# A change to a kernel

A Trainium2 kernel in raw Bass. Each change is traced through the code before it is run; then its result is given, and at the end why.

## The inputs

From the reference program:

~~~python
D_MODEL = 1024
BATCH = 1
SEQ = 256
DEPTH = 2
DEC_BATCH = 8
DEC_SEQ = 1
PAST_LEN = 2048
PAGE_SIZE = 128
PLE_DIM = 256
EPS = 1e-6
ROPE_BASE = 10000.0
CONV_DIM = 512
CONV_WIDTH = 31
CONV_STATE = CONV_WIDTH - 1
RET_HEADS = 4
RET_DK = 128
RET_DV = 256
RET_CHUNK = 128
MLA_HEADS = 8
MLA_Q_LORA = 384
MLA_KV_LORA = 256
MLA_NOPE = 64
MLA_ROPE = 32
MLA_V = 64
MLA_QK = MLA_NOPE + MLA_ROPE
MLA_QBLOCK = 128
D_FF = -(-8 * D_MODEL // (3 * 256)) * 256
IN_SIZES = (2 * CONV_DIM, RET_HEADS * RET_DK, RET_HEADS * RET_DK, RET_HEADS * RET_DV, RET_HEADS * RET_DV,
            MLA_Q_LORA, MLA_KV_LORA, MLA_ROPE, 3 * D_MODEL)
IN_DIM = sum(IN_SIZES)
kernel_name = 'hybrid_conv_retention_mla_decoder_step'
~~~

## The kernel

This version passes the check below. Parts that the changes do not touch are left out, as marked.

~~~python
from contextlib import ExitStack
import numpy as np
import concourse.bass as bass
from concourse import mybir
F32 = mybir.dt.float32
F32R = mybir.dt.float32r
I32 = mybir.dt.int32
ALU = mybir.AluOpType
ACT = mybir.ActivationFunctionType
AX = mybir.AxisListType
ds = bass.ds
P = 128
DEPTH, D, TP, NB = 2, 1024, 256, 8
T = TP + NB
KT = D // P
# ... lines 16 to 19 left out
HM, NOPE, ROPE, VD = 8, 64, 32, 64
QK = NOPE + ROPE
QL, KVL = 384, 256
PAST, PAGE = 2048, 128
NT = PAST // PAGE
FF = 2816
FT = FF // P
# ... lines 27 to 31 left out
B0, C0 = {}, {}
NBLK = NCHUNK = 0
for _name, _b, _c in STAGES:
    B0[_name], C0[_name] = NBLK, NCHUNK
    NBLK += _b
    NCHUNK += _c
RING = 4
# ... lines 39 to 48 left out
for _name, _w in (("g_mix", KT), ("g_ffn", KT), ("g_ple", KT), ("w_dw", CT * 32), ("b_dw", CT), ("g_cln", CT),
                  ("b_cln", CT), ("g_rgn", KT), ("g_qa", 3), ("g_kva", 2), ("g_qn", 1), ("g_kn", 1)):
    VEC[_name] = _n
# ... lines 52 to 58 stand in the diff
        base = -(-nc.sbuf_base // 32) * 32
        top = [0]
        names = {}
        def at_offset(name, cols, offset, dt=F32, shape=None):
            names[name] = (offset, cols * 4)
            return nc.alloc_sbuf_tensor_at(name, [P] + (shape or [cols]), dt, offset=base + offset)
        def place(name, shape, dt=F32):
            cols = int(np.prod(shape))
            off = top[0]
            top[0] += -(-cols * 4 // 32) * 32
            return at_offset(name, cols, off, dt, list(shape))
        xT = place("xT", [KT, T])
        h_hi = place("h_hi", [KT, T], F32R)
        h_lo = place("h_lo", [KT, T], F32R)
        w_raw = [place(f"w_raw{r}", [8 * P]) for r in range(RING)]
        w_hi = [place(f"w_hi{r}", [8 * P], F32R) for r in range(RING)]
# ... lines 75 to 78 left out
        pages = place("pages", [NB * NT], I32)
# ... lines 80 to 84 left out
        off_ukt = top[0]
        uk_t = place("uk_t", [HM, 256])
        zt = place("zt", [4, T])
# ... lines 88 to 94 stand in the diff
        qt_hi = place("qt_hi", [NB, 2, HM], F32R)
        qt_lo = place("qt_lo", [NB, 2, HM], F32R)
# ... lines 97 to 105 stand in the diff
        gate = place("gate", [KT, T])
        off_s = top[0]
        s_hi = place("s_hi", [KT, T], F32R)
        s_lo = place("s_lo", [KT, T], F32R)
# ... lines 110 to 115 stand in the diff
        o = off_u
# ... lines 117 to 120 left out
        qk = at_offset("qk", KT * T, o, F32, [KT, T]); o += KT * T * 4
# ... lines 122 to 130 left out
        state = [at_offset(f"state{i}", 1024, off_ukt + 4096 * i, F32, [HR, DV]) for i in range(2)]
# ... lines 132 to 143 stand in the diff
        qa_lo = at_offset("qa_lo", 3 * T, off_s + 3 * T * 4, F32R, [3, T])
        ckvT = at_offset("ckvT", 2 * T, off_s + 6 * T * 4, F32, [2, T])
        km = at_offset("km", HM * T, off_s + 8 * T * 4, F32, [HM, T])
# ... lines 147 to 161 stand in the diff
        assert base + total <= nc.sbuf_usable_end, (base, total, end1, end2, a_end, nc.sbuf_usable_end)
        ctx.enter_context(nc.sbuf_tensor("arena", [P, (base + total - nc.sbuf_base) // 4 + 1], F32))
        bank = [ctx.enter_context(nc.psum_tensor(f"bank{i}", [P, 512], F32)) for i in range(8)]
        DMA = 16
        class Sem:
            def __init__(self, name, per=1, credit=0):
                self.s = ctx.enter_context(nc.semaphore(name))
                self.per, self.credit = per, credit
            def at(self, l, n):
                return l * self.per + (n + self.credit)
        settled = {e: Sem(f"settled_{i}") for i, e in enumerate((nc.sync.engine, nc.gpsimd.engine, nc.tensor.engine, nc.vector.engine))}
        def settle(eng):
            eng.sem_inc(settled[eng.engine].s, 1)
# ... lines 175 to 177 left out
            def one(self):
                self.n += 1
                return 1
# ... lines 181 to 184 left out
        ident = tb("ident", P)
        ones = tb("ones", P)
        tables_loaded = Sem("tables_loaded")
        w_loaded = [Sem(f"w_loaded{r}", 16 * ((NBLK - r + RING - 1) // RING)) for r in range(RING)]
        w_split = Sem("w_split", NBLK, 1)
        w_high = Sem("w_high", NBLK)
        w_begun = Sem("w_begun", NBLK)
        chunk_ready = Sem("chunk_ready", NCHUNK)
        chunk_free = Sem("chunk_free", NCHUNK, 4)
        h_high = Sem("h_high", 3 * KT)
        h_low = Sem("h_low", 3 * KT)
        x_sq = Sem("x_sq", 3 * KT)
        x_sum = Sem("x_sum", 3 * KT)
        x_root = Sem("x_root", 3)
        rstd_ready = Sem("rstd_ready", 3)
        NEXP = 4 + 8 + 24 + FT + 8
        exp_ready = Sem("exp_ready", NEXP)
# ... lines 202 to 242 left out
        gn_root = Sem("gn_root", HR)
# ... lines 244 to 250 stand in the diff
        kvq_sum = Sem("kvq_sum", 2)
# ... lines 252 to 256 left out
        own_stored = Sem("own_stored", 32)
# ... lines 258 to 280 left out
        at_o = Sem("at_o", HM)
# ... lines 282 to 288 stand in the diff
        c_kss = Sem("c_kss", NB)
# ... lines 290 to 308 left out
        t_lat = Sem("t_lat", NB)
        t_fin = Sem("t_fin", NB)
        uvs_ready = Sem("uvs_ready")
        uvs_copied = Sem("uvs_copied")
        mla_high = Sem("mla_high")
        mla_split = Sem("mla_split")
        mix_done = Sem("mix_done", KT)
        mix_high = Sem("mix_high", KT)
# ... lines 317 to 321 left out
        p_low = Sem("p_low")
# ... lines 323 to 331 stand in the diff
            sp.dma_start(xT[:, :, :], x_in).then_inc(tables_loaded.s, DMA)
            sp.dma_start(vecs[:, :, :], vec_in).then_inc(tables_loaded.s, DMA)
            sp.dma_start(pages[0:1, :], pages_in).then_inc(tables_loaded.s, DMA)
            sp.wait_ge(tables_loaded.s, 4 * DMA)
            with sp.Fori(0, DEPTH) as l:
# ... lines 337 to 340 left out
                def load_blocks(a, b):
                    whole = (b - a) // RING
                    if whole > 0:
                        with sp.Fori(0, whole) as j:
                            for r in range(RING):
                                load_block(j * RING + (a + r), r, j * RING + (a + r - RING + 1))
                    for n in range(a + whole * RING, b):
                        load_block(n, n % RING, n - RING + 1)
                sp.wait_ge(w_split.s, w_split.at(l, 0))
                sp.dma_start(conv_stage[:, :, :, :], conv_in[ds(l, 1)].rearrange("o p c b w -> (o p) c b w"))\
                    .then_inc(conv_state_loaded.s, DMA)
                for r in range(RING):
                    load_block(r, r, 0)
# ... lines 354 to 360 stand in the diff
                def store_state(b, i):
                    sp.wait_ge(st_new.s, st_new.at(l, b + 1))
                    sp.dma_start(ret_sample_out[ds(l * NB + b, 1)].rearrange("o h d e -> d (o h) e"), state[i][:, :, :])\
                        .then_inc(st_stored[i].s, DMA)
# ... lines 365 to 376 left out
                    sp.wait_ge(st_stored[i].s, st_stored[i].at(l, 64))
# ... lines 378 to 402 stand in the diff
            for i in range(2):
                sp.wait_ge(st_stored[i].s, DEPTH * 64)
            sp.wait_ge(x_final.s, 1)
            sp.dma_start(y_out, xT[:, :, :]).then_inc(y_stored.s, DMA)
            sp.wait_ge(y_stored.s, DMA)
        @block.gpsimd
# ... lines 409 to 432 stand in the diff
            pe.wait_ge(tables_loaded.s, 4 * DMA)
# ... lines 434 to 438 left out
            with pe.Fori(0, DEPTH) as l:
# ... lines 440 to 457 left out
                def stream_chunk(stage, m, kt, rhs, wait_k=None):
                    t0 = m * kt
                    chunk(C0[stage] + m, C0[stage] + m,
                          [(B0[stage] + (t0 + k) // 8, B0[stage] + (t0 + k) // 8, (t0 + k) % 8 * P) for k in range(kt)],
                          rhs, wait_k=wait_k)
                h = (h_hi, h_lo)
                s_ = (s_hi, s_lo)
                def token_sums(w):
                    for k in range(KT):
                        pe.wait_ge(x_sq.s, x_sq.at(l, w * KT + k + 1))
                        mm(bank[4][:, 0:T], ones, et[:, k % 4, :], start=k == 0, stop=k == KT - 1).then_inc(x_sum.s, 1)
                def h_there(w):
                    return lambda k: pe.wait_ge(h_low.s, h_low.at(l, w * KT + k + 1))
                pe.wait_ge(chunk_free.s, chunk_free.at(l, 0))
                token_sums(0)
# ... lines 473 to 593 left out
                for step in range(HM + 3):
# ... lines 595 to 599 left out
                    if 0 <= hd < HM:
# ... lines 601 to 603 left out
                        mm(bank[4 + hd % 2][0:QK, 0:T], rot, qm[0:QK, hd, :], start=True, stop=True).then_inc(uq_rot.s, 1)
# ... lines 605 to 611 stand in the diff
                    if step < HM:
# ... lines 613 to 648 left out
                for hd in range(HM):
# ... lines 650 to 658 left out
                    if hd:
                        pe.wait_ge(at_oc.s, at_oc.at(l, hd))
                    r = slice(hd % 2 * VD, hd % 2 * VD + VD)
# ... lines 662 to 675 stand in the diff
                            pe.wait_ge(c_ktc.s, c_ktc.at(l, b + 1))
                        elif tp >= 2:
                            pe.wait_ge(c_lo.s, c_lo.at(l, b * 8 + (tp - 1)))
# ... lines 679 to 685 stand in the diff
                    for tp in range(NT // 2):
                        if tp + 1 < NT // 2:
                            turn_pair(tp + 1)
                        pe.wait_ge(c_lo.s, c_lo.at(l, b * 8 + (tp + 1)))
                        if tp == 0:
# ... lines 691 to 697 stand in the diff
                            ins = mm(o, kpeT[:, t // 4, :], q_pe[i][:, t % 4, :], start=False, stop=True)
                            if t == NT - 1:
# ... lines 700 to 709 left out
                def tail_step(tail, step):
# ... lines 711 to 717 left out
                    else:
                        pe.wait_ge(t_p.s, t_p.at(l, b + 1))
                        pe.wait_ge(t_l.s, t_l.at(l, b + 1))
# ... lines 721 to 738 stand in the diff
                for hd in range(HM):
# ... lines 740 to 744 left out
                with pe.Fori(0, 2) as i:
                    group("gate_c", i, h)
                pe.wait_ge(mla_split.s, mla_split.at(l, 1))
                for m in range(KT):
                    stream_chunk("mla_out", m, 4, (cv_hi, cv_lo))
                with pe.Fori(0, 2) as i:
                    group("w_out", i, s_, lambda k: pe.wait_ge(mix_low.s, mix_low.at(l, k + 1)))
                token_sums(1)
                with pe.Fori(0, 2 * FT // 4) as i:
                    group("ffn_in", i, h, h_there(1))
# ... lines 755 to 763 left out
        def _(act):
            A = act.activation
            def copy(out, in_, **kw):
                return A(out, in_, ACT.Copy, **kw)
            act.sem_inc(v_copied.s, 1)
# ... lines 769 to 774 stand in the diff
                        copy(h_hi[:, k, :], xT[:, k, :], scale=col(gain, k)).then_inc(h_high.s, 1)
                        if k >= 4:
                            act.wait_ge(x_sum.s, x_sum.at(l, w * KT + k - 3))
# ... lines 778 to 807 stand in the diff
                    copy(v_smp[0:NB, ds(i * 512, 512)], bank[6][0:NB, :]).then_inc(v_copied.s, 1)
# ... lines 809 to 821 left out
                for hd in range(HR):
                    act.wait_ge(ret_o.s, ret_o.at(l, hd + 1))
                    copy(oT[:, 2 * hd:2 * hd + 2, 0:TP], bank[6][:, :].rearrange("p (e t) -> p e t", e=2)).then_inc(ret_oc.s, 1)
                    act.wait_ge(ret_st.s, ret_st.at(l, hd + 1))
# ... lines 826 to 831 stand in the diff
                        act.wait_ge(gn_var.s, gn_var.at(l, hd - 1))
                    e = 2 * (hd % 2)
                    A(et[:, e:e + 2, :], oT[:, 2 * hd:2 * hd + 2, :], ACT.Square).then_inc(gn_sq.s, 1)
# ... lines 835 to 853 left out
# ... lines 854 to 866 stand in the diff
                def head_square(k, buf):
                    if k >= 4:
                        act.wait_ge(hn_done.s, hn_done.at(l, k - 3))
                    A(et[0:QK, k % 4, :], buf, ACT.Square).then_inc(hn_sq.s, 1)
                def head_root(k):
# ... lines 872 to 877 stand in the diff
# ... lines 878 to 909 left out
                for hd in range(HM):
# ... lines 911 to 913 left out
                    copy(ap_t[hd % 2][:, :], bank[6][:, 0:3 * P]).then_inc(at_tc.s, 1)
                    act.wait_ge(at_o.s, at_o.at(l, hd + 1))
                    r = slice(hd % 2 * VD, hd % 2 * VD + VD)
# ... lines 917 to 934 stand in the diff
                        act.wait_ge(c_tr.s, c_tr.at(l, b * 8 + (tp + 1)))
                        copy(ct_hi[tp % 2][:, :, :], bank[4 + tp % 2][:, :].rearrange("p (q k) -> p q k", q=4)).then_inc(c_hi.s, 1)
                    high(0)
                    for tp in range(NT // 2):
                        if tp + 1 < NT // 2:
                            high(tp + 1)
                        for u in range(2):
                            t = 2 * tp + u
                            act.wait_ge(c_kn.s, c_kn.at(l, b * NT + (t + 1)))
                            if t == 0:
                                act.wait_ge(c_kss.s, c_kss.at(l, b + 1))
# ... lines 946 to 951 stand in the diff
                            tail_exp(tail)
                def tail_root(b):
                    act.wait_ge(t_tot.s, t_tot.at(l, b + 1))
                    A(kn_r[:, :, :], kn_r[:, :, :], ACT.Sqrt, scale=1.0 / QK, bias=EPS).then_inc(t_root.s, 1)
                def tail_exp(b):
                    act.wait_ge(t_shift.s, t_shift.at(l, b + 1))
# ... lines 958 to 968 stand in the diff
                copy(oM[:, :, TP:T], bank[4][:, 0:4 * NB].rearrange("p (q b) -> p q b", q=4)).then_inc(uvs_copied.s, 1)
                act.wait_ge(uvs_copied.s, uvs_copied.at(l, 1))
# ... lines 971 to 992 stand in the diff
# ... lines 993 to 997 left out
            tt, stt = v.tensor_tensor, v.scalar_tensor_tensor
            def flat(ap):
# ... lines 1000 to 1006 stand in the diff
                def split_x(w, gain):
                    for k in range(KT):
                        v.wait_ge(h_high.s, h_high.at(l, w * KT + k + 1))
                        stt(h_lo[:, k, :], xT[:, k, :], col(gain, k), h_hi[:, k, :].bitcast(F32), ALU.mult, ALU.subtract)\
                            .then_inc(h_low.s, 1)
                    v.wait_ge(x_root.s, x_root.at(l, w + 1))
                    v.reciprocal(rstd[:, :], rstd[:, :]).then_inc(rstd_ready.s, 1)
                    v.wait_ge(rstd_ready.s, rstd_ready.at(l, w + 1))
# ... lines 1015 to 1162 left out
                        v.tensor_scalar(k_mask[i][0:NB, :], k_smp[0:NB, :], tab[0:NB, ds(b + TAB["ident"], 1)], None, ALU.mult)\
# ... lines 1164 to 1285 left out
                def front(b, i, tail):
                    v.wait_ge(c_ksq.s, c_ksq.at(l, b + 1))
                    v.tensor_reduce(sspe[i][:, :], sq[0][:, :, :].rearrange("p h (a r) -> p (h a) r", r=ROPE), AX.X, ALU.add).then_inc(c_kss.s, 1)
                    def low(tp):
                        v.wait_ge(c_hi.s, c_hi.at(l, b * 8 + (tp + 1)))
                        tt(ct_lo[tp % 2][:, :, :], bank[4 + tp % 2][:, :].rearrange("p (q k) -> p q k", q=4),
                           ct_hi[tp % 2][:, :, :].bitcast(F32), ALU.subtract).then_inc(c_lo.s, 1)
                    low(0)
                    for tp in range(NT // 2):
                        if tp + 1 < NT // 2:
                            low(tp + 1)
                        for u in range(2):
                            t = 2 * tp + u
                            v.wait_ge(c_sq.s, c_sq.at(l, b * NT + (t + 1)))
                            v.tensor_reduce(ssq[i][:, t, :], sq[u][:, :, :], AX.X, ALU.add).then_inc(c_ss.s, 1)
                        if tail is not None and tp in (0, 1, 3, 5, 6, 7):
                            tail_step(tail, (0, 1, 3, 5, 6, 7).index(tp))
                def tail_step(tail, step):
# ... lines 1304 to 1309 left out
                    elif step == 1:
                        v.wait_ge(t_root.s, t_root.at(l, b + 1))
# ... lines 1312 to 1318 stand in the diff
                        v.wait_ge(t_mt.s, t_mt.at(l, b + 1))
                        v.tensor_reduce(small[0:HM, 8:9], bank[2][0:HM, 0:P], AX.X, ALU.max).then_inc(dve_step.s, steps.one())
# ... lines 1321 to 1333 left out
                    else:
                        v.wait_ge(t_lat.s, t_lat.at(l, b + 1))
                        tt(small[:, 56:64], bank[2][:, P + 8:P + 16], small[:, 40:48], ALU.add).then_inc(dve_step.s, steps.one())
                        v.wait_ge(dve_step.s, steps.n)
# ... lines 1338 to 1344 stand in the diff
                            ins = tt(lat[:, c, :, ds(b, 1)].rearrange("p h o -> p (h o)"), small[:, 64 + 8 * c:72 + 8 * c], small[:, 56:64], ALU.mult)
                        ins.then_inc(t_fin.s, 1)
# ... lines 1347 to 1355 stand in the diff
                    tail_step((NB - 1, 1), step)
                v.wait_ge(mla_high.s, mla_high.at(l, 1))
                tt(cv_lo[:, 0:4, :], oM[:, :, :], cv_hi[:, 0:4, :].bitcast(F32), ALU.subtract).then_inc(mla_split.s, 1)
                steps_restart()
                v.wait_ge(mla_split.s, mla_split.at(l, 1))
                settle(v)
                gates("gate_c")
# ... lines 1363 to 1439 left out
def kernel(x_prompt, x_sample, p_prompt, p_sample, cache_ckv, cache_kpe, state_ret, state_conv, page_table,
# ... lines 1441 to 1444 left out
    A = np.asarray
# ... lines 1446 to 1454 left out
    def layer_stream(l):
# ... lines 1456 to 1460 left out
        uq = A(w_uq[l]).reshape(3, P, HM, QK).transpose(1, 2, 0, 3).reshape(P, HM, 3 * QK)
# ... lines 1462 to 1489 left out
    n_phys = cache_ckv.shape[1]
    arrays = {
# ... lines 1492 to 1495 left out
        "uv": np.stack([A(w_uv[l]).reshape(2, P, 512).transpose(1, 0, 2) for l in L]),
# ... lines 1497 to 1504 stand in the diff
    }
# ... lines 1506 to 1522 left out
~~~

## The check

Each version is built for the chip and then run in the instruction-level simulator with its race detector on. The run must end, and the outputs must be finite and agree with the reference within bounds. A version can fail by a data race, a semaphore race, a deadlock, NaN or inf, wrong values, a read of memory that it has not written, or a refusal by the build. The simulator fills memory that was never written with NaN and refuses most reads of bytes that still belong to an earlier tile. The race detector takes semaphore waits and drains, with what follows from them, as order. Queue order serves between TensorE's matmuls and transposes, except in the row-tile case below; on another engine it does not order a compute instruction's write after an earlier compute instruction's read, whatever the distance. It also counts as data races, when nothing orders them, two engines on one PSUM bank and 32-partition quadrant, reads included; two matmuls from different row tiles of one tiling mode into one bank and quadrant; and two Pool instructions in which different Q7 cores both read or both write the same 16 partitions, the cores being counted from each operand's start partition. A wait on an engine's compute instruction covers its earlier compute instructions. Most reads of SBUF or PSUM bytes last written under another tensor's name are refused, padding included.

## Change 1, to the kernel above

~~~diff
--- before.py
+++ after.py
@@ -52,7 +52,7 @@
     _n += _w
 NVEC = _n
 GAMMA = [1.0 - 2.0 ** (-5.0 - h) for h in range(HR)]
-def build(nc, x_in, p_in, stream, uk_in, uv_in, ukt_in, vec_in, tab_in, ckv_in, kpe_in, pages_in, state_in, conv_in,
+def build(nc, x_in, p_in, stream, uk_in, uv_in, ukt_in, vec_in, tab_in, cache_in, pages_in, state_in, conv_in,
           y_out, ckv_out, kpe_out, ret_prompt_out, ret_sample_out, conv_prompt_out, conv_sample_out):
     ctx = ExitStack()
     with ctx:
@@ -88,7 +88,6 @@
         et = place("et", [4, T])
         rstd = place("rstd", [T])
         rsb = place("rsb", [2, T])
-        p_raw = place("p_raw", [2, T])
         kpe_own = place("kpe_own", [T])
         ckv_own = place("ckv_own", [2, NB])
         own = place("own", [HM, NB])
@@ -97,9 +96,9 @@
         qpe4 = place("qpe4", [NB, HM])
         lat = place("lat", [2, HM, NB])
         small = place("small", [96])
-        q_hi = [place(f"q_hi{i}", [2, HM], F32R) for i in range(2)]
-        q_lo = [place(f"q_lo{i}", [2, HM], F32R) for i in range(2)]
-        q_pe = [place(f"q_pe{i}", [4, HM]) for i in range(2)]
+        q_hi = [place(f"q_hi{i}", [2, HM], F32R) for i in range(3)]
+        q_lo = [place(f"q_lo{i}", [2, HM], F32R) for i in range(3)]
+        q_pe = [place(f"q_pe{i}", [4, HM]) for i in range(3)]
         off_mix = top[0]
         mix = place("mix", [KT, T])
         off_g = top[0]
@@ -110,6 +109,7 @@
         off_u = top[0]
         a_hi = at_offset("a_hi", FT * T, off_g, F32R, [FT, T])
         a_lo = at_offset("a_lo", FT * T, off_g + FT * T * 4, F32R, [FT, T])
+        p_raw = at_offset("p_raw", 2 * T, -(-(off_g + 2 * FT * T * 4) // 32) * 32, F32, [2, T])
         p_hi = at_offset("p_hi", 2 * T, off_s, F32R, [2, T])
         p_lo = at_offset("p_lo", 2 * T, off_s + 2 * T * 4, F32R, [2, T])
         yconv = at_offset("yconv", CT * T, off_mix, F32, [CT, T])
@@ -132,12 +132,20 @@
         sT = [at_offset(f"sT{i}", 384, off_ukh + 1536 * i, F32, [384]) for i in range(2)]
         k_mask = [at_offset(f"k_mask{i}", 512, off_ukh + 3072 + 2048 * i, F32, [512]) for i in range(2)]
         ret_stage = at_offset("ret_stage", 1024, names["zt"][0], F32, [HR, DV])
-        ckv = [at_offset(f"ckv{i}", NT * KVL, off_u + 16384 * i, F32, [NT, KVL]) for i in range(2)]
-        kpe = [at_offset(f"kpe{i}", NT * ROPE, off_u + 32768 + 2048 * i, F32, [NT, ROPE]) for i in range(2)]
-        o = off_u + 36864
+        KV = KVL + ROPE
+        cache = [at_offset(f"cache{i}", NT * KV, (off_u, off_u + NT * KV * 4, off_g)[i], F32, [NT, KV]) for i in range(3)]
+        o = off_u + 2 * NT * KV * 4
         vm = at_offset("vm", 2 * 512, o, F32, [2, 512])
-        sq = [at_offset(f"sq{i}", 512, o + 2048 * i, F32, [HM, 64]) for i in range(2)]
-        end2 = o + 4096
+        sq = [at_offset(f"sq{i}", 512, names["et"][0] + 2048 * i, F32, [HM, 64]) for i in range(2)]
+        o += 4096
+        ssq = [at_offset(f"ssq{i}", NT * HM, o + 512 * i, F32, [NT, HM]) for i in range(3)]
+        sspe = [at_offset(f"sspe{i}", NT, o + 1536 + 64 * i, F32, [NT]) for i in range(3)]
+        kn_r = at_offset("kn_r", NT * HM, o + 1728, F32, [NT, HM])
+        sc = at_offset("sc", NT * HM, o + 2240, F32, [NT, HM])
+        pr = at_offset("pr", NT * HM, o + 2752, F32, [NT, HM])
+        kpeT = at_offset("kpeT", 512, o - 4096, F32, [4, P])
+        kpe_n = at_offset("kpe_n", 512, o - 2048, F32, [NT, ROPE])
+        end2 = o + 3264
         qm = at_offset("qm", HM * T, off_g, F32, [HM, T])
         sqg = at_offset("sqg", 5 * T, off_g, F32, [5, T])
         qa_hi = at_offset("qa_hi", 3 * T, off_s, F32R, [3, T])
@@ -147,15 +155,8 @@
         ap_s = [at_offset(f"ap_s{i}", 384, off_ukh + 1536 * i, F32, [384]) for i in range(2)]
         ap_t = [at_offset(f"ap_t{i}", 384, off_ukh + 3072 + 1536 * i, F32, [384]) for i in range(2)]
         oM = at_offset("oM", 4 * T, names["zt"][0], F32, [4, T])
-        ct_hi = [at_offset(f"ct_hi{i}", 512, off_s + 4096 * i, F32R, [4, P]) for i in range(2)]
-        ct_lo = [at_offset(f"ct_lo{i}", 512, off_s + 4096 * i + 2048, F32R, [4, P]) for i in range(2)]
-        kpeT = at_offset("kpeT", 512, off_s + 8192, F32, [4, P])
-        o = off_g
-        ssq = [at_offset(f"ssq{i}", NT * HM, o + 512 * i, F32, [NT, HM]) for i in range(2)]
-        sspe = [at_offset(f"sspe{i}", NT, o + 1024 + 64 * i, F32, [NT]) for i in range(2)]
-        kn_r = at_offset("kn_r", NT * HM, o + 1152, F32, [NT, HM])
-        sc = at_offset("sc", NT * HM, o + 1664, F32, [NT, HM])
-        pr = at_offset("pr", NT * HM, o + 2176, F32, [NT, HM])
+        ct_hi = [at_offset(f"ct_hi{i}", 512, off_ukt + 4096 * i, F32R, [4, P]) for i in range(2)]
+        ct_lo = [at_offset(f"ct_lo{i}", 512, off_ukt + 4096 * i + 2048, F32R, [4, P]) for i in range(2)]
         cv_hi, cv_lo = s_hi, s_lo
         a_end = off_g + 2 * FT * T * 4
         total = max(end1, end2, a_end)
@@ -244,7 +245,8 @@
         gn_y = Sem("gn_y", HR)
         gn_high = Sem("gn_high", HR)
         gn_low = Sem("gn_low", HR)
-        mla_w_loaded = Sem("mla_w_loaded", 48)
+        mla_w_loaded = Sem("mla_w_loaded", 32)
+        p_loaded = Sem("p_loaded", 16)
         ukt_loaded = Sem("ukt_loaded", 16)
         kvq_act = Sem("kvq_act", 5)
         qa_low = Sem("qa_low")
@@ -282,7 +284,8 @@
         at_oc = Sem("at_oc", HM)
         uk_high = Sem("uk_high")
         uk_low = Sem("uk_low")
-        ck_loaded = [Sem(f"ck_loaded{i}", 4 * 32 * NT) for i in range(2)]
+        ck_loaded = [Sem(f"ck_loaded{i}", 16 * NT * ((NB - i + 2) // 3)) for i in range(3)]
+        c_kst = Sem("c_kst", NB)
         c_kt = Sem("c_kt", NB)
         c_ktc = Sem("c_ktc", NB)
         c_ksq = Sem("c_ksq", NB)
@@ -323,9 +326,11 @@
         x_final = Sem("x_final")
         dve_step = Sem("dve_step")
         y_stored = Sem("y_stored", 16)
+        SCORES = (6, 7, 3)
         block = ctx.enter_context(nc.Block())
         CUT_RET = (B0["conv_out"] + RING) // RING * RING
         CUT_CACHE = (B0["gate_c"] + RING) // RING * RING
+        CUT_P = B0["ffn_in"] // RING * RING + RING
         @block.sync
         def _(sp):
             sp.dma_start(tab[:, :], tab_in).then_inc(tables_loaded.s, DMA)
@@ -354,7 +359,6 @@
                 load_blocks(RING, CUT_RET)
                 sp.dma_start(uk[:, :, :], uk_in[ds(l, 1)].rearrange("o p c n -> (o p) c n")).then_inc(mla_w_loaded.s, DMA)
                 sp.dma_start(uv[:, :, :], uv_in[ds(l, 1)].rearrange("o p c n -> (o p) c n")).then_inc(mla_w_loaded.s, DMA)
-                sp.dma_start(p_raw[:, :, :], p_in[ds(l, 1)].rearrange("o p c n -> (o p) c n")).then_inc(mla_w_loaded.s, DMA)
                 def load_state(b, i):
                     sp.dma_start(state[i][:, :, :], state_in[ds(l * NB + b, 1)].rearrange("o h d e -> d (o h) e"))\
                         .then_inc(st_loaded[i].s, DMA)
@@ -378,25 +382,32 @@
                 sp.wait_ge(st_o.s, st_o.at(l, NB))
                 sp.dma_start(uk_t[0:NOPE, :, :], ukt_in[ds(l, 1)].rearrange("o p c n -> (o p) c n")).then_inc(ukt_loaded.s, DMA)
                 load_blocks(CUT_RET, CUT_CACHE)
+                n_phys = cache_in.shape[0] // DEPTH
                 def load_cache(b, i):
-                    for t in range(NT):
-                        page = sp.value_load(pages[0:1, ds(b * NT + t, 1)], min_val=0, max_val=ckv_in.shape[0] // DEPTH - 1)
-                        src = page + l * (ckv_in.shape[0] // DEPTH)
-                        sp.dma_start(ckv[i][:, t, :], ckv_in[ds(src, 1)].rearrange("o p c -> (o p) c")).then_inc(ck_loaded[i].s, DMA)
-                        sp.dma_start(kpe[i][:, t, :], kpe_in[ds(src, 1)].rearrange("o p c -> (o p) c")).then_inc(ck_loaded[i].s, DMA)
+                    with sp.Fori(0, NT // 4) as g:
+                        for u in range(4):
+                            page = sp.value_load(pages[0:1, ds(g * 4 + (b * NT + u), 1)], min_val=0, max_val=n_phys - 1)
+                            sp.dma_start(cache[i][:, ds(g * 4 + u, 1), :].rearrange("p t c -> p (t c)"),
+                                         cache_in[ds(page + l * n_phys, 1)].rearrange("o p c -> (o p) c")).then_inc(ck_loaded[i].s, DMA)
                 sp.wait_ge(gn_low.s, gn_low.at(l, HR))
                 sp.wait_ge(gn_high.s, gn_high.at(l, HR))
                 sp.wait_ge(ret_stored.s, ret_stored.at(l, DMA))
                 settle(sp)
-                for i in range(2):
-                    load_cache(i, i)
-                with sp.Fori(0, NB // 2 - 1) as j:
-                    for i in range(2):
-                        sp.wait_ge(t_lat.s, t_lat.at(l, j * 2 + (i + 1)))
-                        sp.wait_ge(c_ksq.s, c_ksq.at(l, j * 2 + (i + 1)))
-                        settle(sp)
-                        load_cache(j * 2 + (i + 2), i)
-                load_blocks(CUT_CACHE, NBLK)
+                load_cache(0, 0)
+                load_cache(1, 1)
+                sp.wait_ge(at_oc.s, at_oc.at(l, HM))
+                sp.wait_ge(own_stored.s, own_stored.at(l, 32))
+                settle(sp)
+                load_cache(2, 2)
+                for b in range(3, NB):
+                    sp.wait_ge(t_lat.s, t_lat.at(l, b - 2))
+                    sp.wait_ge(c_ksq.s, c_ksq.at(l, b - 2))
+                    settle(sp)
+                    load_cache(b, b % 3)
+                load_blocks(CUT_CACHE, CUT_P)
+                sp.wait_ge(t_fin.s, t_fin.at(l, NB))
+                sp.dma_start(p_raw[:, :, :], p_in[ds(l, 1)].rearrange("o p c n -> (o p) c n")).then_inc(p_loaded.s, DMA)
+                load_blocks(CUT_P, NBLK)
             sp.wait_ge(conv_stored.s, DEPTH * 32)
             sp.wait_ge(ret_stored.s, DEPTH * DMA)
             sp.wait_ge(own_stored.s, DEPTH * 32)
@@ -409,24 +420,15 @@
         def _(pool):
             pool.sem_inc(w_split.s, 1)
             with pool.Fori(0, DEPTH) as l:
-                def cut(n, turn, r):
-                    ld = w_loaded[r]
-                    pool.wait_ge(ld.s, turn * DMA + ld.at(l, DMA))
-                    settle(pool)
-                    pool.tensor_copy(w_hi[r][:, :], w_raw[r][:, :]).then_inc(w_high.s, 1)
+                def cut_low(n, r):
                     pool.wait_ge(w_high.s, w_high.at(l, n + 1))
                     pool.tensor_tensor(w_lo[r][:, :], w_raw[r][:, :], w_hi[r][:, :].bitcast(F32), ALU.subtract)\
                         .then_inc(w_split.s, 1)
-                pool.wait_ge(chunk_free.s, chunk_free.at(l, 0))
-                for r in range(RING):
-                    cut(r, 0, r)
-                with pool.Fori(1, NBLK // RING) as j:
+                with pool.Fori(0, NBLK // RING) as j:
                     for r in range(RING):
-                        pool.wait_ge(w_begun.s, w_begun.at(l, j * RING + (r - RING + 2)))
-                        cut(j * RING + r, j, r)
+                        cut_low(j * RING + r, r)
                 for n in range(NBLK // RING * RING, NBLK):
-                    pool.wait_ge(w_begun.s, w_begun.at(l, n - RING + 2))
-                    cut(n, n // RING, n % RING)
+                    cut_low(n, n % RING)
         @block.tensor
         def _(pe):
             mm = pe.matmul
@@ -605,7 +607,7 @@
                     hd = step - 3
                     if hd >= 0:
                         head_sum(hd, bank[6 + hd % 2])
-                pe.wait_ge(mla_w_loaded.s, mla_w_loaded.at(l, 48))
+                pe.wait_ge(mla_w_loaded.s, mla_w_loaded.at(l, 32))
                 pe.wait_ge(q_roped.s, q_roped.at(l, HM))
                 pe.wait_ge(ckv_ready.s, ckv_ready.at(l, 1))
                 for step in range(HM + 2):
@@ -662,14 +664,14 @@
                     mm(bank[7][r, 0:TP], vm[:, 0, hd * VD:hd * VD + VD], ap_t[hd % 2][:, 0:TP], start=True, stop=False)
                     mm(bank[7][r, P:TP], vm[:, 1, hd * VD:hd * VD + VD], ap_t[hd % 2][:, TP:TP + P], start=False, stop=True)\
                         .then_inc(at_o.s, 1)
-                def front(b, i, tail):
+                def front(b, i, tail, turn):
                     ck = ck_loaded[i]
-                    turn = b // 2 if isinstance(b, int) else tail[2]
-                    pe.wait_ge(ck.s, turn * (32 * NT) + ck.at(l, 32 * NT))
+                    pe.wait_ge(ck.s, ck.at(l, (turn + 1) * (DMA * NT)))
+                    pe.wait_ge(c_kst.s, c_kst.at(l, b + 1))
                     if tail is not None:
                         pe.wait_ge(c_lo.s, c_lo.at(l, b * 8))
                     for g in range(4):
-                        ins = pe.transpose(bank[5][:, g * P:g * P + P], kpe[i][:, 4 * g:4 * g + 4, :].rearrange("p t r -> p (t r)"), ident)
+                        ins = pe.transpose(bank[5][:, g * P:g * P + P], kpe_n[:, 4 * g:4 * g + 4, :].rearrange("p t r -> p (t r)"), ident)
                     ins.then_inc(c_kt.s, 1)
                     def turn_pair(tp):
                         if tp == 1:
@@ -679,7 +681,7 @@
                         for u in range(2):
                             for c in range(2):
                                 q = 2 * u + c
-                                ins = pe.transpose(bank[4 + tp % 2][:, q * P:q * P + P], ckv[i][:, 2 * tp + u, c * P:c * P + P], ident)
+                                ins = pe.transpose(bank[4 + tp % 2][:, q * P:q * P + P], cache[i][:, 2 * tp + u, c * P:c * P + P], ident)
                         ins.then_inc(c_tr.s, 1)
                     turn_pair(0)
                     pe.wait_ge(c_q.s, c_q.at(l, b + 1))
@@ -691,7 +693,7 @@
                             pe.wait_ge(c_ktc.s, c_ktc.at(l, b + 1))
                         for u in range(2):
                             t = 2 * tp + u
-                            o = bank[6 + i][:, t * HM:t * HM + HM]
+                            o = bank[SCORES[i]][:, t * HM:t * HM + HM]
                             for c in range(2):
                                 q = 2 * u + c
                                 three(o, (ct_hi[tp % 2][:, q, :], ct_lo[tp % 2][:, q, :]), (q_hi[i][:, c, :], q_lo[i][:, c, :]), c == 0, False)
@@ -721,18 +723,18 @@
                         mm(bank[2][:, P + 8:P + 16], ones, small[:, 48:56], start=True, stop=True)
                         for c in range(2):
                             for t in range(NT):
-                                ins = mm(bank[3][:, c * HM:c * HM + HM], ckv[i][:, t, c * P:c * P + P], pr[:, t, :],
+                                ins = mm(bank[2][:, P + 16 + c * HM:P + 24 + c * HM], cache[i][:, t, c * P:c * P + P], pr[:, t, :],
                                          start=t == 0, stop=t == NT - 1)
                         ins.then_inc(t_lat.s, 1)
                 pe.wait_ge(chunk_free.s, chunk_free.at(l, C0["gate_c"]))
                 pe.wait_ge(at_tc.s, at_tc.at(l, HM))
                 pe.wait_ge(at_oc.s, at_oc.at(l, HM))
                 pe.wait_ge(uk_low.s, uk_low.at(l, 1))
-                front(0, 0, None)
-                with pe.Fori(0, NB // 2 - 1) as j:
-                    front(j * 2 + 1, 1, (j * 2, 0, j))
-                    front(j * 2 + 2, 0, (j * 2 + 1, 1, j + 1))
-                front(NB - 1, 1, (NB - 2, 0, NB // 2 - 1))
+                front(0, 0, None, 0)
+                with pe.Fori(0, 2) as j:
+                    for u in range(3):
+                        front(j * 3 + (u + 1), (u + 1) % 3, (j * 3 + u, u), j + (u + 1) // 3)
+                front(NB - 1, 1, (NB - 2, 0), 2)
                 for step in range(3):
                     tail_step((NB - 1, 1), step)
                 pe.wait_ge(t_fin.s, t_fin.at(l, NB))
@@ -769,6 +771,13 @@
             act.wait_ge(tables_loaded.s, 4 * DMA)
             act.wait_ge(q_pe_zeroed.s, 1)
             with act.Fori(0, DEPTH) as l:
+                def cut(j, n_static):
+                    r = n_static % RING
+                    if n_static >= RING:
+                        act.wait_ge(w_begun.s, w_begun.at(l, j * RING + (n_static - RING + 2)))
+                    ld = w_loaded[r]
+                    act.wait_ge(ld.s, ld.at(l, j * DMA + (n_static // RING + 1) * DMA))
+                    copy(w_hi[r][:, :], w_raw[r][:, :]).then_inc(w_high.s, 1)
                 def split_x(w, gain, there):
                     for k in range(KT):
                         there(k)
@@ -778,30 +787,40 @@
                         A(et[:, k % 4, :], xT[:, k, :], ACT.Square).then_inc(x_sq.s, 1)
                     act.wait_ge(x_sum.s, x_sum.at(l, (w + 1) * KT))
                     A(rstd[:, :], bank[4][:, 0:T], ACT.Sqrt, scale=1.0 / D, bias=EPS).then_inc(x_root.s, 1)
-                def exps(stage, i, slots):
+                def exps(stage, i, slots, cuts=True):
                     for r in slots:
+                        if cuts:
+                            cut(i, B0[stage] + r + 3)
                         act.wait_ge(chunk_free.s, chunk_free.at(l, i * 4 + (C0[stage] + r + 1)))
                         A(et[:, r, :], zt[:, r, :], ACT.Exp, scale=-1.0).then_inc(exp_ready.s, 1)
                 act.wait_ge(vec_ready.s, vec_ready.at(l, 1))
-                split_x(0, "g_mix", lambda k: None)
+                act.wait_ge(chunk_free.s, chunk_free.at(l, 0))
+                split_x(0, "g_mix", lambda k: cut(0, k) if k < 3 else None)
                 act.wait_ge(conv_state_loaded.s, conv_state_loaded.at(l, DMA))
                 copy(u_smp[:, :, :, 0:30], conv_stage[:, :, :, :]).then_inc(conv_state_placed.s, 1)
                 for c in range(CT):
                     ins = A(yconv[:, c, :], tb("rope_c", T), ACT.Identity, scale=0.0, bias=col("b_dw", c))
                 ins.then_inc(conv_biased.s, 1)
                 with act.Fori(0, 2) as i:
-                    exps("glu", i, (1, 3))
+                    for r in (1, 3):
+                        cut(i, B0["glu"] + r + 2)
+                        exps("glu", i, (r,))
                 act.wait_ge(u_ready.s, u_ready.at(l, 1))
                 copy(conv_new[:, :, :, :], u_smp[:, :, :, 1:31]).then_inc(conv_new_ready.s, 1)
                 act.wait_ge(conv_new_ready.s, conv_new_ready.at(l, 1))
                 act.dma_start(conv_sample_out[ds(l, 1)].rearrange("o p c b w -> (o p) c b w"), conv_new[:, :, :, :]).then_inc(conv_stored.s, DMA)
                 act.dma_start(conv_prompt_out[ds(l, 1)].rearrange("o p c w -> (o p) c w"), u_ext[:, :, TP:TP + 30]).then_inc(conv_stored.s, DMA)
+                with act.Fori(0, 2) as i:
+                    for r in range(4):
+                        cut(i, B0["qk"] + r + 3)
                 act.wait_ge(k_turned.s, k_turned.at(l, 1))
                 for hd in range(HR):
                     for c in range(2):
                         copy(k_nat[:, c, hd * P:hd * P + P], bank[4 + c][:, hd * P:hd * P + P], scale=tb("kdec", 1, c * HR + hd))
                 copy(k_smp[0:NB, :], bank[6][0:NB, :]).then_inc(k_copied.s, 1)
                 with act.Fori(0, 2) as i:
+                    for r in range(4):
+                        cut(i, B0["v"] + r + 3)
                     act.wait_ge(v_turned.s, v_turned.at(l, i + 1))
                     for c in range(2):
                         copy(v_nat[:, c, ds(i * 512, 512)], bank[4 + c][:, :])
@@ -826,6 +845,8 @@
                     copy(ret_stage[:, hd, :], bank[7][:, 0:DV]).then_inc(ret_stc.s, 1)
                 act.wait_ge(ret_stc.s, ret_stc.at(l, HR))
                 act.dma_start(ret_prompt_out[ds(l, 1)].rearrange("o h d e -> d (o h) e"), ret_stage[:, :, :]).then_inc(ret_stored.s, DMA)
+                for n in range(B0["conv_out"], B0["gate_b"]):
+                    cut(0, n + 3)
                 def gn_square(hd):
                     act.wait_ge(gn_c.s, gn_c.at(l, hd + 1))
                     if hd >= 2:
@@ -854,13 +875,18 @@
                 gn_hi(3)
                 with act.Fori(0, 2) as i:
                     exps("gate_b", i, range(4))
+                with act.Fori(0, 2) as i:
+                    for r in range(4):
+                        cut(i, B0["ret_out"] + r + 3)
                 for m in range(5):
+                    cut(0, B0["kvq"] + m + 3)
                     act.wait_ge(chunk_free.s, chunk_free.at(l, C0["kvq"] + m + 1))
                     z = zt[:, (0, 1, 2, 3, 0)[m], :]
                     ins = A(sqg[:, m, :], z, ACT.Square)
                     if m < 3:
                         ins = copy(qa_hi[:, m, :], z, scale=col("g_qa", m))
                     ins.then_inc(kvq_act.s, 1)
+                cut(0, B0["kvq"] + 5 + 3)
                 for n, width in enumerate((QL, KVL)):
                     act.wait_ge(kvq_sum.s, kvq_sum.at(l, n + 1))
                     A(rsb[:, n, :], bank[4 + n][:, 0:T], ACT.Sqrt, scale=1.0 / width, bias=EPS).then_inc(kvq_root.s, 1)
@@ -872,6 +898,8 @@
                     act.wait_ge(hn_sum.s, hn_sum.at(l, k + 1))
                     A(et[0:QK, k % 4, :], bank[6 + k % 2][0:QK, 0:T], ACT.Sqrt, scale=1.0 / QK, bias=EPS).then_inc(hn_root.s, 1)
                 for step in range(HM + 2):
+                    if step in (0, 3, 6):
+                        cut(0, B0["uq"] + step // 3 + 3)
                     if step < HM:
                         act.wait_ge(q_roped.s, q_roped.at(l, step + 1))
                         head_square(step, qm[0:QK, step, :])
@@ -917,18 +945,23 @@
                     copy(oM[r, hd // 2, 0:TP], bank[7][r, 0:TP]).then_inc(at_oc.s, 1)
                 act.wait_ge(own_stored.s, own_stored.at(l, 32))
                 copy(uk_hi[:, :, :], uk[:, :, :]).then_inc(uk_high.s, 1)
-                def front(b, i, tail, turn):
+                def gather_rope(b, i, turn):
+                    ck = ck_loaded[i]
+                    act.wait_ge(ck.s, ck.at(l, (turn + 1) * (DMA * NT)))
+                    if not isinstance(b, int) or b:
+                        act.wait_ge(c_ksq.s, c_ksq.at(l, b))
+                    copy(kpe_n[:, :, :], cache[i][:, :, KVL:KV]).then_inc(c_kst.s, 1)
+                def front(b, i, tail, follows):
                     copy(q_hi[i][:, :, :], qt_hi[:, ds(b, 1)].rearrange("p o c h -> p (o c) h").bitcast(F32))
                     copy(q_lo[i][:, :, :], qt_lo[:, ds(b, 1)].rearrange("p o c h -> p (o c) h").bitcast(F32))
                     for r in range(4):
                         rows = slice(r * ROPE, r * ROPE + ROPE)
                         ins = copy(q_pe[i][rows, r, :], qpe4[rows, ds(b, 1), :].rearrange("p o h -> p (o h)"))
                     ins.then_inc(c_q.s, 1)
-                    ck = ck_loaded[i]
-                    act.wait_ge(ck.s, turn * (32 * NT) + ck.at(l, 32 * NT))
                     if tail is not None:
                         act.wait_ge(c_ss.s, c_ss.at(l, b * NT))
-                    A(sq[0][:, :, :].rearrange("p h n -> p (h n)"), kpe[i][:, :, :].rearrange("p t r -> p (t r)"), ACT.Square).then_inc(c_ksq.s, 1)
+                    act.wait_ge(c_kst.s, c_kst.at(l, b + 1))
+                    A(sq[0][:, :, :].rearrange("p h n -> p (h n)"), kpe_n[:, :, :].rearrange("p t r -> p (t r)"), ACT.Square).then_inc(c_ksq.s, 1)
                     act.wait_ge(c_kt.s, c_kt.at(l, b + 1))
                     copy(kpeT[:, :, :], bank[5][:, :].rearrange("p (g k) -> p g k", g=4)).then_inc(c_ktc.s, 1)
                     def high(tp):
@@ -946,6 +979,8 @@
                             elif t >= 2 or tail is not None:
                                 act.wait_ge(c_ss.s, c_ss.at(l, b * NT + (t - 1)))
                             A(sq[u][:, :, :], bank[u][:, :].rearrange("p (h n) -> p h n", h=HM), ACT.Square).then_inc(c_sq.s, 1)
+                        if tp == 4 and follows is not None:
+                            gather_rope(b + 1, (i + 1) % 3, follows)
                         if tail is not None and tp == 0:
                             tail_root(tail)
                         if tail is not None and tp == 5:
@@ -958,11 +993,12 @@
                     A(pr[:, :, :], sc[:, :, :], ACT.Exp, scale=ATT_SCALE)
                     A(small[:, 40:48], small[:, 32:40], ACT.Exp, scale=ATT_SCALE).then_inc(t_p.s, 1)
                 act.wait_ge(qt_low.s, qt_low.at(l, 1))
+                gather_rope(0, 0, 0)
                 front(0, 0, None, 0)
-                with act.Fori(0, NB // 2 - 1) as j:
-                    front(j * 2 + 1, 1, j * 2, j)
-                    front(j * 2 + 2, 0, j * 2 + 1, j + 1)
-                front(NB - 1, 1, NB - 2, NB // 2 - 1)
+                with act.Fori(0, 2) as j:
+                    for u in range(3):
+                        front(j * 3 + (u + 1), (u + 1) % 3, j * 3 + u, j + (u + 2) // 3)
+                front(NB - 1, 1, NB - 2, None)
                 tail_root(NB - 1)
                 tail_exp(NB - 1)
                 act.wait_ge(uvs_ready.s, uvs_ready.at(l, 1))
@@ -971,22 +1007,36 @@
                 copy(cv_hi[:, 0:4, :], oM[:, :, :]).then_inc(mla_high.s, 1)
                 with act.Fori(0, 2) as i:
                     exps("gate_c", i, range(4))
-                act.wait_ge(mix_done.s, mix_done.at(l, KT))
                 for k in range(KT):
+                    if k % 2 == 0:
+                        cut(0, B0["mla_out"] + k // 2 + 3)
+                    act.wait_ge(mix_done.s, mix_done.at(l, k + 1))
                     copy(s_hi[:, k, :], mix[:, k, :]).then_inc(mix_high.s, 1)
-                split_x(1, "g_ffn", lambda k: act.wait_ge(chunk_free.s, chunk_free.at(l, C0["w_out"] + k + 1)))
+                def out_there(k):
+                    cut(0, B0["w_out"] + k + 3)
+                    act.wait_ge(chunk_free.s, chunk_free.at(l, C0["w_out"] + k + 1))
+                split_x(1, "g_ffn", out_there)
                 with act.Fori(0, 2 * FT // 4) as i:
                     exps("ffn_in", i, (0,))
                     for u in range(2):
+                        cut(i, B0["ffn_in"] + 2 * u + 1 + 3)
                         act.wait_ge(ffn_a.s, ffn_a.at(l, i * 2 + (u + 1)))
                         copy(a_hi[:, ds(i * 2 + u, 1), :].rearrange("p o t -> p (o t)"), zt[:, 2 * u, :]).then_inc(ffn_high.s, 1)
                         if u == 0:
                             exps("ffn_in", i, (2,))
-                split_x(2, "g_ple", lambda k: act.wait_ge(chunk_free.s, chunk_free.at(l, C0["ffn_out"] + k + 1)))
-                act.wait_ge(mla_w_loaded.s, mla_w_loaded.at(l, 48))
+                def down_there(m):
+                    for n in range(-(-m * FT // 8), -(-(m + 1) * FT // 8)):
+                        cut(0, B0["ffn_out"] + n + 3)
+                    act.wait_ge(chunk_free.s, chunk_free.at(l, C0["ffn_out"] + m + 1))
+                split_x(2, "g_ple", down_there)
+                act.wait_ge(p_loaded.s, p_loaded.at(l, DMA))
                 copy(p_hi[:, :, :], p_raw[:, :, :]).then_inc(p_high.s, 1)
-                with act.Fori(0, 2) as i:
-                    exps("ple_gate", i, range(4))
+                for r in range(KT):
+                    n = B0["ple_gate"] + r + 3
+                    if n < NBLK:
+                        cut(0, n)
+                    act.wait_ge(chunk_free.s, chunk_free.at(l, C0["ple_gate"] + r + 1))
+                    A(et[:, r % 4, :], zt[:, r % 4, :], ACT.Exp, scale=-1.0).then_inc(exp_ready.s, 1)
         @block.vector
         def _(v):
             steps = Steps()
@@ -1000,7 +1050,7 @@
                 return ap.rearrange("p o t -> p (o t)")
             v.wait_ge(tables_loaded.s, 4 * DMA)
             v.sem_inc(chunk_free.s, 4)
-            for i in range(2):
+            for i in range(3):
                 ins = v.memset(q_pe[i][:, :, :], 0.0)
             ins.then_inc(q_pe_zeroed.s, 1)
             with v.Fori(0, DEPTH) as l:
@@ -1312,7 +1362,7 @@
                         v.reciprocal(kn_r[:, :, :], kn_r[:, :, :]).then_inc(dve_step.s, steps.one())
                         v.wait_ge(dve_step.s, steps.n)
                         v.wait_ge(c_sc.s, c_sc.at(l, b + 1))
-                        tt(sc[:, :, :], bank[6 + i][:, 0:NT * HM].rearrange("p (t h) -> p t h", t=NT), kn_r[:, :, :], ALU.mult).then_inc(dve_step.s, steps.one())
+                        tt(sc[:, :, :], bank[SCORES[i]][:, 0:NT * HM].rearrange("p (t h) -> p t h", t=NT), kn_r[:, :, :], ALU.mult).then_inc(dve_step.s, steps.one())
                         v.wait_ge(dve_step.s, steps.n)
                         v.tensor_reduce(small[:, 0:8], sc[:, :, :].rearrange("p t h -> p h t"), AX.X, ALU.max).then_inc(t_mx.s, 1)
                     elif step == 2:
@@ -1338,7 +1388,7 @@
                         v.reciprocal(small[:, 56:64], small[:, 56:64]).then_inc(dve_step.s, steps.one())
                         v.wait_ge(dve_step.s, steps.n)
                         for c in range(2):
-                            stt(small[:, 64 + 8 * c:72 + 8 * c], small[:, 40:48], ckv_own[:, c, ds(b, 1)], bank[3][:, c * HM:c * HM + HM],
+                            stt(small[:, 64 + 8 * c:72 + 8 * c], small[:, 40:48], ckv_own[:, c, ds(b, 1)], bank[2][:, P + 16 + c * HM:P + 24 + c * HM],
                                       ALU.mult, ALU.add).then_inc(dve_step.s, steps.one())
                         v.wait_ge(dve_step.s, steps.n)
                         for c in range(2):
@@ -1347,9 +1397,9 @@
                 steps_restart()
                 front(0, 0, None)
                 steps_restart()
-                with v.Fori(0, NB // 2 - 1) as j:
-                    front(j * 2 + 1, 1, (j * 2, 0))
-                    front(j * 2 + 2, 0, (j * 2 + 1, 1))
+                with v.Fori(0, 2) as j:
+                    for u in range(3):
+                        front(j * 3 + (u + 1), (u + 1) % 3, (j * 3 + u, u))
                     steps_restart()
                 front(NB - 1, 1, (NB - 2, 0))
                 for step in range(6):
@@ -1497,8 +1547,7 @@
         "ukt": np.stack([A(w_uk[l]).reshape(KVL, HM, NOPE).transpose(2, 1, 0) for l in L]),
         "vec": np.stack([vectors(l) for l in L]).transpose(1, 0, 2),
         "tab": constants(),
-        "ckv": A(cache_ckv).reshape(DEPTH * n_phys, PAGE, KVL),
-        "kpe": A(cache_kpe).reshape(DEPTH * n_phys, PAGE, ROPE),
+        "cache": np.concatenate([A(cache_ckv), A(cache_kpe)], 3).reshape(DEPTH * n_phys, PAGE, KVL + ROPE),
         "pages": A(page_table).reshape(1, NB * NT),
         "state": A(state_ret).reshape(DEPTH * NB, HR, DK, DV),
         "conv": A(state_conv).reshape(DEPTH, NB, TAPS - 1, CT, P).transpose(0, 4, 3, 1, 2),
~~~

### Trace

1. Hunks in order.
 - Signature and arrays: `cache_in` replaces `ckv_in` and `kpe_in`.
 - Layout: `q_hi`, `q_lo`, `q_pe` become three slots; `p_raw` moves past `a_lo`; `cache0`/`cache1` lie at `off_u`, `cache2` at `off_g`; `sq` moves onto `et`; `ssq` to `pr` go above `vm`; `kpeT` and `kpe_n` lie on `vm`; `ct_hi`/`ct_lo` on `uk_t`.
 - Semaphores: `mla_w_loaded` becomes 32, `p_loaded` and `c_kst` are new, `ck_loaded` has three, `SCORES` picks banks 6, 7, 3, and `CUT_P` is new.
 - SP: paged loads in a `Fori`, three cache slots, `p_raw` after `t_fin`.
 - Pool keeps only `cut_low`; ACT gets `cut`.
 - PE: three-slot fronts, latent sums in bank 2.
 - ACT: `gather_rope`, cuts spread through every stage, a changed `mix_done` wait, an unrolled `ple_gate`.
 - DVE: matching slots and banks.

2. Cache slots. `(NB - i + 2) // 3` gives 3, 3, 2, matching batches 0,3,6 / 1,4,7 / 2,5. PE with j=0 runs b=1 slot 1 turn 0, b=2 slot 2 turn 0, b=3 slot 0 turn 1. With j=1 it runs b=4, 5, 6 with turns 1, 1, 2, and the last is b=7, slot 1, turn 2. ACT's `follows = j + (u + 2) // 3` gives b=2 turn 0, b=3 turn 1, b=4 turn 1. All agree. SP reloads b=3 after `t_lat.at(l, 1)` and `c_ksq.at(l, 1)`, so the latent products and the gather of batch 0 are over.

3. Bytes. NT*KV*4 = 16*288*4 = 18432, so two slots end at `off_u` + 36864, where `vm` begins. `cache2` covers `gate`, `s_hi` and 1536 bytes of the next tensor, km's first heads. SP waits for `at_oc` 8 and `own_stored` 32 before loading it. The readers of `qm` for `qt` and `own` are left out, so this order is not settled by print.

4. Does `kpe_n` on `vm` hit a live read? `gather_rope(0, 0, 0)` follows eight waits on `at_o` on ACT, and those increments sit on the last `vm` matmuls, so the reads are over. For the next batch ACT has already waited `c_kt` before writing `kpeT`, so PE's transposes of `kpe_n` are done, and `c_ksq.at(l, b)` covers its own earlier read. `ct_hi` on `uk_t` comes after ACT's `qt_low` wait; the product that reads `uk_t` is not printed. The next layer's `load_state` follows SP's `t_fin.at(l, NB)`.

5. Weight ring. ACT's `cut` for block n waits, where `n_static` is at least `RING`, for `w_begun` n-2, so there block n-3 is begun and n-4, which held the slot, is past. Pool's low half follows `w_high`. SP refills `w_raw` after `w_split`, which follows both readers. Are all blocks cut once, in order? `split_x` cuts 0..2; `glu` gives 3, 4, 5, 6 and then 7..10; `qk` gives 11..18; `kvq` gives six, `uq` three. `gate_c` gives +3..+10, so it ends at `mla_out`+2. `mla_out` gives +3..+6, `w_out` +3..+10, and `ffn_in` four a trip. `ffn_out`'s 22 blocks and `ple_gate` follow on.

6. Could the cuts starve behind SP's cache loads? ACT cuts `gate_c`..`gate_c`+2 inside the head loop, before `at_oc`, and SP later waits for `at_oc`. With the other stages multiples of four and `kvq` plus `uq` nine blocks, `gate_c` is 1 mod 4. Then `CUT_CACHE` = `gate_c`+3 and blocks up to `gate_c`+2 are loaded earlier. This closes exactly, on stage widths inferred from the cut counts, since the list is left out.

7. `p_raw`: its bytes at about `off_u`+21120 lie inside `cache1`. The load comes after `t_fin.at(l, NB)`, past every `t_lat`. SP reaches that wait having loaded only up to `CUT_P`, about `ffn_in`+3, and those loads need nothing of `p_raw`. No cycle appears. What the next layer puts there is left out.

8. PSUM: slot 2's scores go to bank 3, free since the latent sums moved to bank 2, columns P+16..P+32. They sit beside `P + 8:P + 16`, already written there in the same tail step, and DVE reads both after `t_lat`. The sums are complete groups run one after another, so a new start does not disturb a finished one.

9. The changed mix wait. Before: `act.wait_ge(mix_done.s, mix_done.at(l, KT))` ahead of all copies. After: for each k, `mix_done.at(l, k + 1)` and then `copy(s_hi[:, k, :], mix[:, k, :])`. Which readers of `s_hi` did the old wait cover? The layout has `cv_hi, cv_lo = s_hi, s_lo`, and ACT itself wrote `cv_hi[:, 0:4, :]` from `oM`. PE runs `for m in range(KT): stream_chunk("mla_out", m, 4, (cv_hi, cv_lo))`, so every one of eight chunks reads slots 0..3 of `s_hi`.

10. Run it by hand. At k=0 ACT does the cut of `mla_out`+3, waiting for `w_begun` of `mla_out`+1, that is, chunk 0 or 1 started. It then waits for one `mix_done` and overwrites `s_hi[:, 0, :]`. With `chunk_free` granting four chunks ahead, PE may have chunks 1..4 in flight, and chunks 5..7 cannot be over merely because chunk 0's mix is. Chunk 7 still multiplies `cv_hi[:, 0, :]`.
 At k=1, 2, 3 the same happens to slots 1..3. At k=2 the cut asks for `mla_out`+2 blocks begun, chunk 2 or 3. Only k=7's wait stands for chunk 7, and slots 4..7 were never `cv` data.

11. Could another wait give the order? Between the `gate_c` `exps` and this loop ACT has only the cuts and `mix_done`. The largest cut, k=6, asks for `w_begun` `mla_out`+4, which is past the copies of slots 0..3. DVE's increment of `mix_done` is left out, but KT a layer with one per k matches one per chunk, and four chunk buffers force the first chunk's consumption before the fifth. Nothing orders the writes after PE's later reads.

12. Weighing. The overwrite of `cv_hi` through `s_hi` is met in the first layer on every schedule, since no semaphore path covers it. Wrong sums would follow from it, but the detector sees the unordered pair of accesses first. The unseen readers around `cache2` and `p_raw` are only possible faults. The forecast is a data race between ACT's copy into `s_hi` and PE's `mla_out` matmuls.

Verdict before the run: it fails with a data race (chance of passing: 5 in 100).

### Result

The version failed with a data race.

~~~text
RaceCondition: Single-core race (core 0)
WRITE(s_hi_96) without proper synchronization with prior op READ(s_hi_96) which is PE instruction #4466, but this WRITE is only synchronized with PE instructions through #4427.
Prior Instruction I-5959 :  PE Matmult out=[dt.float32@bank2_set:[[512, 128], [1, 264]]] in=[dt.float32r@s_hi_96_set:[[2112, 128], [1, 264]], dt.float32r@w_lo3_63_set:[[1024, 128], [1, 128]]] start_tensor_calc=False stop_tensor_calc=False tile_size=(128, 128) tile_position=(0, 0) 
Current Instruction I-9301 : ACT Activation wait:S[mix_done]>=R[Activation_tmp_8039] out=[dt.float32r@s_hi_96_set:[[2112, 128], [1, 264]]] in=[dt.float32@mix_94_set:[[2112, 128], [1, 264]], 0, 1, 0] func=ActivationFunctionType.Copy  update:S[mix_high]++1
~~~

## Trying a fix

Steps 9 to 11 found it: I-9301 is ACT's per-`k` copy into `s_hi`, PE #4466 (I-5959) a later `mla_out` read through `cv_hi`, and `mix_done` orders only through #4427. The repair must hold every copy for all `KT` mixes, with the four cuts ahead.

~~~diff
--- before.py
+++ after.py
@@ -1008,8 +1008,8 @@
                 with act.Fori(0, 2) as i:
                     exps("gate_c", i, range(4))
+                for k in range(0, KT, 2):
+                    cut(0, B0["mla_out"] + k // 2 + 3)
+                act.wait_ge(mix_done.s, mix_done.at(l, KT))
                 for k in range(KT):
-                    if k % 2 == 0:
-                        cut(0, B0["mla_out"] + k // 2 + 3)
-                    act.wait_ge(mix_done.s, mix_done.at(l, k + 1))
                     copy(s_hi[:, k, :], mix[:, k, :]).then_inc(mix_high.s, 1)
                 def out_there(k):
~~~

With the full count, the first write to `s_hi` follows the last `mla_out` chunk, as in the passing kernel. The four cuts keep their order; the last needs only block `mla_out`+3 begun, which needs no `mix_high` as far as printed, so no cycle appears. The main risk is a fault hidden until now: later stages and the second layer's reuse of `p_raw` and cache bytes rest partly on left-out lines. A pass is more likely than not. Chance of passing: 77 in 100.

The patched version deadlocked.

~~~text
DeadlockException: Deadlock detected!
simulate(): machine quiescent with 42 timeline(s) still parked — deadlock:
  core 0 I-13873: parked on SemWait { wait: SyncWait { sync_type: semaphore, id: 109, ant_name: Some("w_split"), wait_mode: sem_ge_reg, wait_value: None, wait_reg: Some("SP_tmp_1566") }, receive_overhead_ns: 0 }
  core 0 I-13879: parked on DeviceAcquire { device: Engine { engine: Pool, component: WAIT_STAGE }, role: OTHER, parts: DeviceParts { mask: 65535, mode: 0 } }
  core 0 I-14553: parked on SemWait { wait: SyncWait { sync_type: semaphore, id: 112, ant_name: Some("chunk_ready"), wait_mode: sem_ge_reg, wait_value: None, wait_reg: Some("DVE_tmp_13447") }, receive_overhead_ns: 11 }
[cut]
~~~

### A second try, on top of the first

The run reported no race, so the first repair is not refuted; a fault behind it likely shows. The message, cut after three entries, has SP on `w_split` and DVE on `chunk_ready`; Pool's entry names no semaphore. In `split_x(2)`, `down_there(4)` ends at n = 13, cutting `ffn_out`+16. ACT then waits on `x_sum` for the first sum of w = 2. PE likely issues `token_sums(2)` after all eight `ffn_out` chunks, as `token_sums(1)` follows `w_out`. Those need blocks to +21, whose cuts ACT holds behind that wait: a cycle. In `w_out`, k = 4 cuts +7, the last block, in time. The change's `down_there` set it off. This repair issues every `ffn_out` cut before that wait; `m` = 4 is the last such place.

~~~diff
--- before.py
+++ after.py
@@ -1025,6 +1025,7 @@
                         if u == 0:
                             exps("ffn_in", i, (2,))
+                edges = [-(-m * FT // 8) for m in range(5)] + [FT] * 4
                 def down_there(m):
-                    for n in range(-(-m * FT // 8), -(-(m + 1) * FT // 8)):
+                    for n in range(edges[m], edges[m + 1]):
                         cut(0, B0["ffn_out"] + n + 3)
                     act.wait_ge(chunk_free.s, chunk_free.at(l, C0["ffn_out"] + m + 1))
~~~

At `m` = 4 ACT now cuts n = 11 to 21, each block once and in order. The last cut needs block `ffn_out`+21 begun, in chunk 7, which needs chunk 3 evicted, and ACT has already waited for that. So `token_sums(2)` can run and `x_sum` arrives. Each cut keeps its `w_begun` wait, so no slot is overwritten early. Remaining risk: `ple_gate` and the second layer, which no run has shown clean. Chance of passing: 77 in 100.

The patched version passed the check.

The run passes: neither the race nor the deadlock remains. It was not run on a chip. The first patch removes the race and the second the deadlock; the second was run only on top of the first. The guessed place of `token_sums(2)` fits but stays left out. "The repair must hold every copy" is too strong: by step 10, slots 4..7 were never `cv` data. The first patch gives up ACT's copying during the mixes; the second also cuts n = 19 to 21 at `m` = 4, earlier than needed.

## Why change 1 failed

The rule is the check's: a write and an earlier read on another engine need a semaphore path, and slots 0..3 of `s_hi` are also `cv_hi`. Before the change one wait on `mix_done` for `KT` stood before all the copies.

A chip would likely be harmed (not run): the Trainium skill's architecture overview says engines run in parallel and unsynchronised access is a real hazard, so later chunks could multiply mixed values.

The runs showed a second fault. An engine takes its own instructions in order, so a wait must not stand ahead of work that its signal needs. Before the change Pool made the cuts, and its loop waited for each block on the weight semaphores `w_loaded`, `w_begun` and `w_high`, not on `x_sum`; ACT parked in `split_x` had no cut behind it in its own stream. The change put both into one ACT stream, and the deadlock showed once the race was gone.

The trace in hindsight. The forecast of a data race was right. Steps 9 to 11 decided it, with step 11 resting on DVE's left-out `mix_done` increments. The deadlock was not foreseen: step 5 checked that each block is cut once and in order, and step 6 looked for starvation behind SP's cache loads, on stage widths inferred from the cuts. Neither set the cuts inside `split_x` against its `x_sum` waits. Steps 3 and 7 left readers around `cache2` and `p_raw` open; the patched version moves neither placement and passed, so the check finds no fault there.

To carry over. When one wait for a whole stage is split into per-item waits, list every reader of the destination under all its aliases, and check that each item's wait, or another order before the write, covers the last read of that slot, not only the arrival of its own source. When work moves to another engine, check also that no wait in that engine's stream stands ahead of work which its own signal needs.
